# Two layers of latent attention, gated delta rule, convolution and gated feed-forward

A Trainium2 kernel in Tile, and a series of changes to it. Each change is traced through the code, then its result is given.

The kernel keeps 256 tokens of width 2048 in `xs` as two chunks of 128 partitions and runs `DEPTH` = 2 layers over them. `dense` streams weights by DMA into `wpool`, splits the weights into a high and a low F32R part, takes activations already split the same way, and accumulates three products per step in PSUM tiles of tag `acc`. Each layer has a gated delta rule in two directions, latent attention with rotary positions and a 31-tap convolution branch, which meet in `w_out`, followed by a gated feed-forward. Scratch comes from 66 slots of 2 KiB under tag `u`, from double-buffered small tiles tagged by name, and from four PSUM banks of tag `tp`. Tile derives the semaphores and slot releases from the accesses to each tile.

## The inputs

The reference program's inputs, by name, type and shape:

~~~text
x: float32 [1, 256, 2048]
positions: int32 [1, 256]
pre_mix_norm: float32 [2, 2048]
w_in: float32 [2, 2048, 4176]
q_a_norm: float32 [2, 512]
w_uq: float32 [2, 512, 1536]
kv_a_norm: float32 [2, 512]
w_ukv: float32 [2, 512, 2048]
conv_dw_w: float32 [2, 31, 1, 512]
conv_dw_b: float32 [2, 512]
conv_ln_g: float32 [2, 512]
conv_ln_b: float32 [2, 512]
gdn_conv_w: float32 [2, 5, 1, 1536]
gdn_a_log: float32 [2, 2, 4]
gdn_dt_bias: float32 [2, 2, 4]
gdn_out_norm: float32 [2, 128]
w_out: float32 [2, 2048, 2048]
post_mix_norm: float32 [2, 2048]
pre_ffn_norm: float32 [2, 2048]
w_gate: float32 [2, 2048, 5632]
w_up: float32 [2, 2048, 5632]
w_down: float32 [2, 5632, 2048]
post_ffn_norm: float32 [2, 2048]
~~~

## The kernel

This version passes the check below.

~~~python
import math
from contextlib import ExitStack
import concourse.bass as bass
import concourse.tile as tile
from concourse import mybir
from concourse.masks import make_identity
from concourse._compat import with_exitstack
F32 = mybir.dt.float32
F32R = mybir.dt.float32r
I32 = mybir.dt.int32
AF = mybir.ActivationFunctionType
ALU = mybir.AluOpType
AX = mybir.AxisListType
P = 128
EPS = 1e-6
DM = 2048
SEQ = 256
NT = 2
DEPTH = 2
DFF = 5632
NH = 8
GH = 4
CONVW = 31
SHORT = 5
ATT_SCALE = 192 ** -0.5
MAGIC = 12582912.0
C_CQ, C_CKV, C_KR, C_A, C_G = 0, 512, 1024, 1088, 1600
C_GQ, C_GK, C_GV, C_GZ, C_AB = 2112, 2624, 3136, 3648, 4160
@with_exitstack
def kernel_body(
    ctx: ExitStack,
    tc: tile.TileContext,
    x, positions, pre_mix_norm, w_in, q_a_norm, w_uq, kv_a_norm, w_ukv,
    conv_dw_w, conv_dw_b, conv_ln_g, conv_ln_b, gdn_conv_w, gdn_a_log, gdn_dt_bias,
    gdn_out_norm, w_out, post_mix_norm, pre_ffn_norm, w_gate, w_up, w_down,
    post_ffn_norm, inv_freq, out,
):
    nc = tc.nc
    act, dve, pe, pool, sync = nc.scalar, nc.vector, nc.tensor, nc.gpsimd, nc.sync
    const = ctx.enter_context(tc.tile_pool(name="const", bufs=1))
    upool = ctx.enter_context(tc.tile_pool(name="upool", bufs=66))
    wpool = ctx.enter_context(tc.tile_pool(name="wpool", bufs=3))
    small = ctx.enter_context(tc.tile_pool(name="small", bufs=2))
    psa = ctx.enter_context(tc.tile_pool(name="psa", bufs=4, space=bass.MemoryType.PSUM))
    psb = ctx.enter_context(tc.tile_pool(name="psb", bufs=4, space=bass.MemoryType.PSUM))
    def U(dt=F32):
        return upool.tile([P, 512], dt, tag="u", name="u")
    def TP():
        return psb.tile([P, 512], F32, tag="tp", name="tp")
    def SM(n, tag=None):
        return small.tile([P, n], F32, tag=tag or f"sm{n}", name="sm")
    def v3(ap, a):
        return ap.rearrange("p (a b) -> p a b", a=a)
    def bc(ap, axis, n):
        ap = ap.unsqueeze(axis)
        shp = list(ap.shape)
        shp[axis] = n
        return ap.broadcast_to(shp)
    xs = const.tile([P, NT, DM], F32, name="xs")
    for c in range(4):
        for t in range(NT):
            sync.dma_start(xs[:, t, c * 512:(c + 1) * 512],
                           x[t * P:(t + 1) * P, c * 512:(c + 1) * 512])
    ident = const.tile([P, P], F32, name="ident")
    make_identity(nc, ident)
    NV = 53
    vec_list = [(pre_mix_norm, 16), (pre_ffn_norm, 16), (q_a_norm, 4), (kv_a_norm, 4),
                (conv_ln_g, 4), (conv_ln_b, 4), (conv_dw_b, 4), (gdn_out_norm, 1)]
    voff = {}
    vrows = U()
    r0 = 0
    for l in range(DEPTH):
        for i, (ap, n) in enumerate(vec_list):
            act.dma_start(vrows[r0:r0 + n, 0:P], ap[l].rearrange("(c p) -> c p", p=P))
            voff[(l, i)] = r0
            r0 += n
    for l in range(DEPTH):
        act.dma_start(vrows[0:4 * CONVW, (1 + l) * P:(2 + l) * P],
                      conv_dw_w[l].rearrange("j o (c p) -> (j o c) p", p=P))
    for l in range(DEPTH):
        act.dma_start(vrows[60 * l:60 * l + 60, 3 * P:4 * P],
                      gdn_conv_w[l].rearrange("j o (c p) -> (j o c) p", p=P))
    cols = const.tile([P, 4, P], F32, name="cols")
    vps = TP()
    for i, n in enumerate((NV * DEPTH, 4 * CONVW, 4 * CONVW, 60 * DEPTH)):
        pe.transpose(vps[:, i * P:i * P + n], vrows[0:n, i * P:(i + 1) * P], ident[0:n, 0:n])
        dve.tensor_copy(out=cols[:, i, 0:n], in_=vps[:, i * P:i * P + n])
    def vcol(l, i, c):
        o = voff[(l, i)] + c
        return cols[:, 0, o:o + 1]
    PRE_MIX, PRE_FFN, QA, KVA, LNG, LNB, DWB, ONORM = range(8)
    ones = const.tile([P, P], F32, name="ones")
    pool.memset(ones, 1.0)
    def masked(dst, src, pattern, base, cm):
        pool.affine_select(out=dst, in_=src, pattern=pattern, compare_op=ALU.is_ge, fill=0.0,
                           base=base, channel_multiplier=cm)
    incl = const.tile([P, 2, P], F32, name="incl")
    masked(incl[:, 0], ones, [[1, P]], 0, -1)
    masked(incl[:, 1], ones, [[-1, P]], 0, 1)
    sfx = const.tile([P, 2, P], F32, name="sfx")
    masked(sfx[:, 0], ones, [[-1, P]], -1, 1)
    masked(sfx[:, 1], ones, [[1, P]], -1, -1)
    half = v3(U()[:, 0:256], 2)
    masked(half[:, 0], ones, [[0, P]], 63, -1)
    masked(half[:, 1], ones, [[0, P]], -64, 1)
    cen = const.tile([P, 2, P], F32, name="cen")
    dve.tensor_tensor(out=cen, in0=incl, in1=half, op=ALU.subtract)
    lim = const.tile([P, 2, P], F32, name="lim")
    dve.tensor_scalar(out=lim, in0=incl, scalar1=1e30, scalar2=-1e5, op0=ALU.mult, op1=ALU.add)
    LV = [1, 2, 4, 8, 16, 32, 64]
    lvm = const.tile([P, len(LV), 2, P], F32, name="lvm")
    pool.memset(lvm, 0.0)
    for k, s in enumerate(LV):
        nb = P // (2 * s)
        o4 = ones.rearrange("p (n h s) -> p n h s", n=nb, h=2)
        m0 = lvm[:, k, 0].rearrange("p (n h s) -> p n h s", n=nb, h=2)
        m1 = lvm[:, k, 1].rearrange("p (n h s) -> p n h s", n=nb, h=2)
        masked(m0[:, :, 1, :], o4[:, :, 1, :], [[-2 * s, nb], [0, s]], 0, 1)
        masked(m0[:, :, 1, :], m0[:, :, 1, :], [[2 * s, nb], [0, s]], s - 1, -1)
        masked(m1[:, :, 0, :], o4[:, :, 0, :], [[-2 * s, nb], [0, s]], -s, 1)
        masked(m1[:, :, 0, :], m1[:, :, 0, :], [[2 * s, nb], [0, s]], 2 * s - 1, -1)
    posi = const.tile([P, NT], I32, name="posi")
    act.dma_start(posi, positions.rearrange("o (t p) -> p (o t)", p=P))
    invb = const.tile([P, 32], F32, name="invb")
    act.dma_start(invb, inv_freq.rearrange("(o n) -> o n", o=1).broadcast_to([P, 32]))
    posf = const.tile([P, NT], F32, name="posf")
    dve.tensor_copy(out=posf, in_=posi)
    ang = U()[:, 0:64]
    kk = U()[:, 0:64]
    for t in range(NT):
        dve.tensor_scalar(out=ang[:, t * 32:(t + 1) * 32], in0=invb, scalar1=posf[:, t:t + 1],
                          scalar2=None, op0=ALU.mult)
    dve.tensor_scalar(out=kk, in0=ang, scalar1=1.0 / (2 * math.pi), scalar2=MAGIC,
                      op0=ALU.mult, op1=ALU.add)
    dve.tensor_scalar(out=kk, in0=kk, scalar1=-MAGIC, scalar2=None, op0=ALU.add)
    two_pi = 2 * math.pi
    parts = []
    rest = two_pi
    for bits in (5, 13, 21):
        q = math.floor(rest * 2 ** bits) / 2 ** bits
        parts.append(q)
        rest -= q
    parts.append(rest)
    for q in parts:
        dve.scalar_tensor_tensor(out=ang, in0=kk, scalar=-q, in1=ang, op0=ALU.mult, op1=ALU.add)
    tab = const.tile([P, 2, NT, 32], F32, name="tab")
    tabf = tab.rearrange("p s t n -> p s (t n)")
    dve.tensor_copy(out=tabf[:, 1], in_=ang)
    dve.tensor_scalar(out=tabf[:, 0], in0=ang, scalar1=math.pi / 2, scalar2=None, op0=ALU.add)
    wr = U()[:, 0:128]
    wr3 = v3(wr, 2)
    for sgn in (1.0, -1.0):
        dve.tensor_scalar(out=wr3, in0=tabf, scalar1=sgn, scalar2=math.pi, op0=ALU.mult,
                          op1=ALU.is_gt)
        dve.scalar_tensor_tensor(out=tabf, in0=wr3, scalar=-sgn * two_pi, in1=tabf,
                                 op0=ALU.mult, op1=ALU.add)
    pi32 = 3.1415925
    dve.tensor_scalar(out=tabf, in0=tabf, scalar1=pi32, scalar2=-pi32, op0=ALU.min, op1=ALU.max)
    act.activation(out=tabf, in_=tabf, func=AF.Sin)
    cosT, sinT = tab[:, 0], tab[:, 1]
    alog = const.tile([P, DEPTH, 8], F32, name="alog")
    dtb = const.tile([P, DEPTH, 8], F32, name="dtb")
    for l in range(DEPTH):
        act.dma_start(alog[:, l], gdn_a_log[l].rearrange("d h -> (d h)").unsqueeze(0).broadcast_to([P, 8]))
        act.dma_start(dtb[:, l], gdn_dt_bias[l].rearrange("d h -> (d h)").unsqueeze(0).broadcast_to([P, 8]))
    ealog = const.tile([P, DEPTH, 8], F32, name="ealog")
    act.activation(out=ealog, in_=alog, func=AF.Exp)
    one_c = ones[:, 0:1]
    def rsqrt(v, mul, eps, n, tag):
        w = SM(n, f"rsw{n}")
        y = SM(n, tag + "y")
        t = SM(n, f"rst{n}")
        dve.tensor_scalar(out=w, in0=v, scalar1=mul, scalar2=eps, op0=ALU.mult, op1=ALU.add)
        dve.tensor_scalar(out=y.bitcast(I32), in0=w.bitcast(I32), scalar1=1, scalar2=None,
                          op0=ALU.logical_shift_right)
        dve.tensor_scalar(out=y.bitcast(I32), in0=y.bitcast(I32), scalar1=-1,
                          scalar2=0x5F3759DF, op0=ALU.mult, op1=ALU.add)
        for _ in range(3):
            dve.tensor_tensor(out=t, in0=y, in1=y, op=ALU.mult)
            dve.scalar_tensor_tensor(out=t, in0=t, scalar=-0.5, in1=w, op0=ALU.mult, op1=ALU.mult)
            dve.scalar_tensor_tensor(out=y, in0=t, scalar=1.5, in1=y, op0=ALU.add, op1=ALU.mult)
        return y
    def hilo(hi, lo, src):
        act.copy(out=hi, in_=src)
        dve.tensor_tensor(out=lo, in0=src, in1=hi.bitcast(F32), op=ALU.subtract)
    def hilo_col(hi, lo, src, col):
        act.activation(out=hi, in_=src, func=AF.Identity, scale=col)
        dve.scalar_tensor_tensor(out=lo, in0=src, scalar=col, in1=hi.bitcast(F32),
                                 op0=ALU.mult, op1=ALU.subtract)
    def dense(lhs, ks, n, load, evac, first=None, ch=2):
        acc = [psa.tile([P, 512], F32, tag="acc", name="acc") for _ in range(NT)]
        for u in range(0, len(ks), ch):
            kc = ks[u:u + ch]
            m = len(kc)
            ws = wpool.tile([P, 1024], F32, tag="ws", name="ws", bufs=4)
            wv = ws[:, 0:m * n].rearrange("p (c n) -> p c n", c=m)
            load(wv, kc[0], m)
            wh = wpool.tile([P, 1024], F32R, tag="wh", name="wh")
            wl = wpool.tile([P, 1024], F32R, tag="wl", name="wl")
            hilo(wh[:, 0:m * n], wl[:, 0:m * n], ws[:, 0:m * n])
            for c, k in enumerate(kc):
                i = u + c
                rh = wh[:, c * n:(c + 1) * n]
                rl = wl[:, c * n:(c + 1) * n]
                for t in range(NT):
                    xh, xl = lhs(k, t)
                    o = acc[t][:, 0:n]
                    pe.matmul(o, xh, rh, start=(i == 0), stop=False)
                    pe.matmul(o, xl, rh, start=False, stop=False)
                    pe.matmul(o, xh, rl, start=False, stop=(i == len(ks) - 1))
        for t in range(NT):
            evac(t, acc[t][:, 0:n])
    def wload(w, n0, n):
        def load(dst, k0, m):
            sync.dma_start(dst, w[k0 * P:(k0 + m) * P, n0:n0 + n].rearrange("(c p) n -> p c n", p=P))
        return load
    def norm_T(src, ncp, l, vi):
        tiles = []
        for cp in range(ncp):
            ps = TP()
            for c in range(2):
                for t in range(NT):
                    pe.transpose(ps[:, c * 256 + t * P:c * 256 + (t + 1) * P],
                                 src(2 * cp + c, t), ident)
            hi, lo = U(F32R), U(F32R)
            for c in range(2):
                s = slice(c * 256, (c + 1) * 256)
                hilo_col(hi[:, s], lo[:, s], ps[:, s], vcol(l, vi, 2 * cp + c))
            tiles.append((hi, lo))
        return tiles
    def pair_lhs(tiles):
        def lhs(k, t):
            hi, lo = tiles[k // 2]
            o = (k % 2) * 256 + t * P
            return hi[:, o:o + P], lo[:, o:o + P]
        return lhs
    def row_rstd(l, name):
        ssq = SM(NT, "xssq")
        for t in range(NT):
            part = SM(4, "xpart")
            for c in range(4):
                junk = U()
                act.activation(out=junk, in_=xs[:, t, c * 512:(c + 1) * 512], func=AF.Square,
                               accum_out=part[:, c:c + 1])
            dve.tensor_reduce(out=ssq[:, t:t + 1], in_=part, axis=AX.X, op=ALU.add)
        return rsqrt(ssq, 1.0 / DM, EPS, NT, name)
    def residual(parts, ssqp, rname):
        for t in range(NT):
            ssq = SM(1, "rssq")
            dve.tensor_reduce(out=ssq, in_=ssqp[t], axis=AX.X, op=ALU.add)
            r = rsqrt(ssq, 1.0 / DM, EPS, 1, rname)
            for c in range(4):
                xv = xs[:, t, c * 512:(c + 1) * 512]
                dve.scalar_tensor_tensor(out=xv, in0=parts[(c, t)], scalar=r[:, 0:1], in1=xv,
                                         op0=ALU.mult, op1=ALU.add)
    wb = {}
    def post_weight(ap, l):
        w = [U() for _ in range(4)]
        for c in range(4):
            sync.dma_start(w[c], ap[l, c * 512:(c + 1) * 512].unsqueeze(0).broadcast_to([P, 512]))
        return w
    for l in range(DEPTH):
        hT = norm_T(lambda c, t: xs[:, t, c * P:(c + 1) * P], 8, l, PRE_MIX)
        hl = pair_lhs(hT)
        rx = row_rstd(l, "rx")
        K16 = list(range(16))
        kr0 = U()
        gab = SM(32, "gab")
        def load_misc(dst, k0, m):
            rows = w_in[l, k0 * P:(k0 + m) * P]
            sync.dma_start(dst[:, :, 0:64], rows[:, C_KR:C_KR + 64].rearrange("(c p) n -> p c n", p=P))
            sync.dma_start(dst[:, :, 64:80], rows[:, C_AB:C_AB + 16].rearrange("(c p) n -> p c n", p=P))
        def ev_misc(t, ps):
            act.activation(out=kr0[:, t * 64:(t + 1) * 64], in_=ps[:, 0:64], func=AF.Identity,
                           scale=rx[:, t:t + 1])
            dve.tensor_scalar(out=gab[:, t * 16:(t + 1) * 16], in0=ps[:, 64:80],
                              scalar1=rx[:, t:t + 1], scalar2=None, op0=ALU.mult)
        dense(hl, K16, 80, load_misc, ev_misc, ch=8)
        def proj(n0, func=AF.Identity):
            o = [U(), U()]
            def ev(t, ps):
                act.activation(out=o[t], in_=ps, func=func, scale=rx[:, t:t + 1])
            dense(hl, K16, 512, wload(w_in[l], n0, 512), ev)
            return o
        gqn = proj(C_GQ)
        gkn = proj(C_GK)
        gvn = proj(C_GV)
        def rotate(dst, src, cs, sn):
            a = src.shape[1]
            u1, u2 = U()[:, 0:128], U()[:, 0:128]
            u1v = v3(u1, 4)[:, 0:2 * a].rearrange("p (a h) n -> p a h n", h=2)
            u2v = v3(u2, 4)[:, 0:2 * a].rearrange("p (a h) n -> p a h n", h=2)
            s4 = src.rearrange("p a (h n) -> p a h n", h=2)
            dve.tensor_tensor(out=u1v, in0=s4, in1=bc(cs, 2, 2), op=ALU.mult)
            dve.tensor_tensor(out=u2v, in0=s4, in1=bc(sn, 2, 2), op=ALU.mult)
            dve.tensor_tensor(out=dst[:, :, 0:32], in0=u1v[:, :, 0], in1=u2v[:, :, 1], op=ALU.subtract)
            dve.tensor_tensor(out=dst[:, :, 32:64], in0=u1v[:, :, 1], in1=u2v[:, :, 0], op=ALU.add)
        krr = U()
        krr3 = krr[:, 0:256].rearrange("p (t r n) -> p t r n", t=NT, r=2)
        rotate(krr3[:, :, 0], v3(kr0[:, 0:128], 2), cosT, sinT)
        dve.tensor_copy(out=krr3[:, :, 1], in_=krr3[:, :, 0])
        krT = U()
        ps = TP()
        for t in range(NT):
            pe.transpose(ps[:, t * P:(t + 1) * P], krr[:, t * P:(t + 1) * P], ident)
        act.copy(out=krT[:, 0:256], in_=ps[:, 0:256])
        gab5 = gab.rearrange("p (t d k h) -> p t d k h", t=NT, d=2, k=2)
        xa = SM(16, "xa")
        xa4 = xa.rearrange("p (t d h) -> p t d h", t=NT, d=2)
        dve.tensor_tensor(out=xa4, in0=gab5[:, :, :, 0], in1=bc(dtb[:, l].rearrange("p (d h) -> p d h", d=2), 1, NT), op=ALU.add)
        nax = SM(16, "nax")
        dve.scalar_tensor_tensor(out=nax, in0=xa, scalar=-1.0, in1=xa, op0=ALU.mult, op1=ALU.min)
        act.activation(out=nax, in_=nax, func=AF.Exp)
        act.activation(out=nax, in_=nax, func=AF.Ln, bias=one_c)
        dve.scalar_tensor_tensor(out=xa, in0=xa, scalar=0.0, in1=nax, op0=ALU.max, op1=ALU.add)
        gg = SM(16, "gg")
        dve.scalar_tensor_tensor(out=v3(gg, NT), in0=v3(xa, NT), scalar=-1.0,
                                 in1=bc(ealog[:, l], 1, NT), op0=ALU.mult, op1=ALU.mult)
        gg4 = gg.rearrange("p (t d h) -> p t d h", t=NT, d=2)
        beta = SM(16, "beta")
        be4 = beta.rearrange("p (t d h) -> p t d h", t=NT, d=2)
        dve.tensor_scalar(out=be4, in0=gab5[:, :, :, 1], scalar1=-1.0, scalar2=80.0,
                          op0=ALU.mult, op1=ALU.min)
        act.activation(out=beta, in_=beta, func=AF.Exp)
        dve.tensor_scalar(out=beta, in0=beta, scalar1=1.0, scalar2=None, op0=ALU.add)
        dve.reciprocal(out=beta, in_=beta)
        gps = TP()
        gp5 = gps[:, 0:48].rearrange("p (d k t h) -> p d k t h", d=2, k=3, t=NT)
        for d in range(2):
            for k, m in enumerate((cen, incl, sfx)):
                pe.matmul(gp5[:, d, k], m[:, d], gg4[:, :, d], start=True, stop=True)
        gcs = SM(48, "gcs")
        dve.tensor_copy(out=gcs, in_=gps[:, 0:48])
        gcs5 = gcs.rearrange("p (d k t h) -> p d k t h", d=2, k=3, t=NT)
        egs = SM(32, "egs")
        act.activation(out=v3(egs, 2), in_=v3(gcs, 2)[:, :, 8:24], func=AF.Exp)
        eg5 = egs.rearrange("p (d k t h) -> p d k t h", d=2, k=2, t=NT)
        def short_conv(nat, base):
            outs = [U(), U()]
            for cp in range(2):
                src = U()
                ps = TP()
                for c in range(2):
                    for t in range(NT):
                        hc = 2 * cp + c
                        pe.transpose(ps[:, c * 256 + t * P:c * 256 + (t + 1) * P],
                                     nat[t][:, hc * P:(hc + 1) * P], ident)
                act.copy(out=src, in_=ps)
                for c in range(2):
                    ci = base + 2 * cp + c
                    for n, j in enumerate((2, 0, 1, 3, 4)):
                        off = j - 2
                        lo, hi = max(0, -off), min(SEQ, SEQ - off)
                        wc = cols[:, 3, 60 * l + 12 * j + ci:60 * l + 12 * j + ci + 1]
                        o = outs[cp][:, c * 256 + lo:c * 256 + hi]
                        i = src[:, c * 256 + lo + off:c * 256 + hi + off]
                        if n == 0:
                            dve.tensor_scalar(out=o, in0=i, scalar1=wc, scalar2=None, op0=ALU.mult)
                        else:
                            dve.scalar_tensor_tensor(out=o, in0=i, scalar=wc, in1=o,
                                                     op0=ALU.mult, op1=ALU.add)
                act.activation(out=outs[cp], in_=outs[cp], func=AF.Silu)
            return outs
        qT = short_conv(gqn, 0)
        kT = short_conv(gkn, 4)
        vT = short_conv(gvn, 8)
        def hsl(tl, h, t):
            return tl[h // 2][:, (h % 2) * 256 + t * P:(h % 2) * 256 + (t + 1) * P]
        nps = TP()
        for i, tl in enumerate((qT, kT)):
            for cp in range(2):
                sq = U()
                act.activation(out=sq, in_=tl[cp], func=AF.Square)
                for c in range(2):
                    for t in range(NT):
                        j = i * 8 + t * 4 + 2 * cp + c
                        pe.matmul(nps[:, 2 * j:2 * j + 2], sq[:, c * 256 + t * P:c * 256 + (t + 1) * P],
                                  ones[:, 0:2], start=True, stop=True)
        nss = SM(16, "nss")
        dve.tensor_copy(out=nss, in_=nps[:, 0:32].rearrange("p (n b) -> p n b", b=2)[:, :, 0])
        rn = rsqrt(nss, 1.0, EPS, 16, "rn")
        rq = rn[:, 0:8]
        rk = rn[:, 8:16]
        vn_ = [U(), U()]
        kd = [U(), U()]
        kdec = SM(8, "kdec")
        for t in range(NT):
            dve.tensor_tensor(out=kdec[:, t * 4:t * 4 + 4], in0=eg5[:, t, 1, t], in1=rk[:, t * 4:t * 4 + 4],
                              op=ALU.mult)
            ps = TP()
            for h in range(GH):
                pe.transpose(ps[:, h * P:(h + 1) * P], hsl(vT, h, t), ident)
            act.copy(out=vn_[t], in_=ps)
            ps = TP()
            for h in range(GH):
                pe.transpose(ps[:, h * P:(h + 1) * P], hsl(kT, h, t), ident)
            dve.tensor_tensor(out=v3(kd[t], 4), in0=v3(ps, 4), in1=bc(kdec[:, t * 4:t * 4 + 4], 2, P),
                              op=ALU.mult)
        for cp in range(2):
            ps = TP()
            for c in range(2):
                for t in range(NT):
                    j = t * 4 + 2 * cp + c
                    pe.matmul(ps[:, c * 256 + t * P:c * 256 + (t + 1) * P],
                              rk[:, j:j + 1].broadcast_to([P, P]), ident, start=True, stop=True)
            dve.tensor_tensor(out=kT[cp], in0=kT[cp], in1=ps, op=ALU.mult)
        osb = [U(), U()]
        negc = SM(32, "negc")
        dve.tensor_scalar(out=negc, in0=egs, scalar1=-1.0, scalar2=None, op0=ALU.mult)
        neg5 = negc.rearrange("p (d k t h) -> p d k t h", d=2, k=2, t=NT)
        for h in range(GH):
            M = [(d, t) for d in range(2) for t in range(NT)]
            pg = TP()
            for i, (d, t) in enumerate(M):
                pe.matmul(pg[:, i * P:(i + 1) * P], gg4[:, t, d, h:h + 1].broadcast_to([P, P]), cen[:, d],
                          start=True, stop=True)
            D = U()
            for i, (d, t) in enumerate(M):
                dve.scalar_tensor_tensor(out=D[:, i * P:(i + 1) * P], in0=pg[:, i * P:(i + 1) * P],
                                         scalar=gcs5[:, d, 0, t, h:h + 1], in1=lim[:, d],
                                         op0=ALU.subtract, op1=ALU.min)
            act.activation(out=D, in_=D, func=AF.Exp)
            kq = TP()
            for t in range(NT):
                pe.matmul(kq[:, t * P:(t + 1) * P], hsl(kT, h, t), hsl(kT, h, t), start=True, stop=True)
                pe.matmul(kq[:, (2 + t) * P:(3 + t) * P], hsl(kT, h, t), hsl(qT, h, t), start=True, stop=True)
            pb = TP()
            for i, (d, t) in enumerate(M):
                pe.matmul(pb[:, i * P:(i + 1) * P], be4[:, t, d, h:h + 1].broadcast_to([P, P]), ident,
                          start=True, stop=True)
            Pm, B = U(), U()
            dve.tensor_tensor(out=v3(Pm, 2), in0=v3(D, 2), in1=bc(kq[:, 256:512], 1, 2), op=ALU.mult)
            dve.tensor_tensor(out=v3(B, 2), in0=v3(D, 2), in1=bc(kq[:, 0:256], 1, 2), op=ALU.mult)
            dve.tensor_tensor(out=B, in0=B, in1=pb, op=ALU.mult)
            B4 = B.rearrange("p (d t n) -> p d t n", d=2, t=NT)
            R, L = U(), U()
            for k, s in enumerate(LV):
                bo = U()
                for d in range(2):
                    pool.tensor_tensor(out=v3(bo, 4)[:, 2 * d:2 * d + 2], in0=B4[:, d],
                                       in1=bc(lvm[:, k, d], 1, NT), op=ALU.mult)
                if k == 0:
                    dve.tensor_tensor(out=v3(R, 4), in0=bc(ident, 1, 4), in1=v3(bo, 4), op=ALU.subtract)
                    ps = TP()
                    for i in range(4):
                        pe.transpose(ps[:, i * P:(i + 1) * P], R[:, i * P:(i + 1) * P], ident)
                    act.copy(out=L, in_=ps)
                    continue
                ps = TP()
                for i in range(4):
                    sl = slice(i * P, (i + 1) * P)
                    pe.matmul(ps[:, sl], bo[:, sl], L[:, sl], start=True, stop=True)
                X = U()
                act.copy(out=X, in_=ps)
                pr = TP()
                for i in range(4):
                    sl = slice(i * P, (i + 1) * P)
                    pe.matmul(pr[:, sl], X[:, sl], R[:, sl], start=True, stop=True)
                if s < 64:
                    pl = TP()
                    for i in range(4):
                        sl = slice(i * P, (i + 1) * P)
                        pe.matmul(pl[:, sl], R[:, sl], X[:, sl], start=True, stop=True)
                    dve.tensor_tensor(out=L, in0=L, in1=pl, op=ALU.subtract)
                dve.tensor_tensor(out=R, in0=R, in1=pr, op=ALU.subtract)
            for i, (d, t) in enumerate(M):
                act.activation(out=R[:, i * P:(i + 1) * P], in_=R[:, i * P:(i + 1) * P],
                               func=AF.Identity, scale=be4[:, t, d, h:h + 1])
            hs = slice(h * P, (h + 1) * P)
            vw = U()
            ps = TP()
            for d in range(2):
                m = 2 * d + d
                pe.matmul(ps[:, d * P:(d + 1) * P], R[:, m * P:(m + 1) * P], vn_[d][:, hs], start=True, stop=True)
            dve.tensor_copy(out=vw[:, 0:256], in_=ps[:, 0:256])
            S = U()
            for d in range(2):
                pe.matmul(ps[:, (2 + d) * P:(3 + d) * P], kd[d][:, hs], vw[:, d * P:(d + 1) * P],
                          start=True, stop=True)
            act.copy(out=S[:, 0:256], in_=ps[:, 256:512])
            ps = TP()
            for d in range(2):
                t = 1 - d
                pe.matmul(ps[:, d * P:(d + 1) * P], hsl(kT, h, t), S[:, d * P:(d + 1) * P], start=True, stop=True)
                pe.matmul(ps[:, (2 + d) * P:(3 + d) * P], hsl(qT, h, t), S[:, d * P:(d + 1) * P], start=True, stop=True)
            for d in range(2):
                t = 1 - d
                dve.scalar_tensor_tensor(out=S[:, (2 + d) * P:(3 + d) * P], in0=ps[:, d * P:(d + 1) * P],
                                         scalar=neg5[:, d, 0, t, h:h + 1], in1=vn_[t][:, hs],
                                         op0=ALU.mult, op1=ALU.add)
            qs = U()
            for d in range(2):
                t = 1 - d
                act.activation(out=qs[:, t * P:(t + 1) * P], in_=ps[:, (2 + d) * P:(3 + d) * P],
                               func=AF.Identity, scale=eg5[:, d, 0, t, h:h + 1])
            ps = TP()
            for d in range(2):
                m = 2 * d + 1 - d
                pe.matmul(ps[:, d * P:(d + 1) * P], R[:, m * P:(m + 1) * P], S[:, (2 + d) * P:(3 + d) * P],
                          start=True, stop=True)
            dve.tensor_copy(out=vw[:, 256:512], in_=ps[:, 0:256])
            ps = TP()
            for t in range(NT):
                for d in range(2):
                    m = 2 * d + t
                    vsl = vw[:, d * P:(d + 1) * P] if t == d else vw[:, (2 + d) * P:(3 + d) * P]
                    pe.matmul(ps[:, t * P:(t + 1) * P], Pm[:, m * P:(m + 1) * P], vsl,
                              start=(d == 0), stop=(d == 1))
            for t in range(NT):
                dve.tensor_tensor(out=osb[t][:, hs], in0=qs[:, t * P:(t + 1) * P], in1=ps[:, t * P:(t + 1) * P],
                                  op=ALU.add)
        def latent(n0, nm):
            o = [U(), U()]
            ssq = SM(NT, nm + "s")
            def ev(t, ps):
                dve.tensor_scalar(out=o[t], in0=ps, scalar1=rx[:, t:t + 1], scalar2=None, op0=ALU.mult)
                junk = U()
                act.activation(out=junk, in_=o[t], func=AF.Square, accum_out=ssq[:, t:t + 1])
            dense(hl, K16, 512, wload(w_in[l], n0, 512), ev)
            r = rsqrt(ssq, 1.0 / 512, EPS, NT, nm)
            return o, r
        cq, r_q = latent(C_CQ, "lq")
        cqT = norm_T(lambda c, t: cq[t][:, c * P:(c + 1) * P], 2, l, QA)
        ckv, r_kv = latent(C_CKV, "lk")
        ckvT = norm_T(lambda c, t: ckv[t][:, c * P:(c + 1) * P], 2, l, KVA)
        gate = proj(C_G, AF.Sigmoid)
        glu = [U(), U()]
        def ev_a(t, ps):
            dve.scalar_tensor_tensor(out=glu[t], in0=ps, scalar=rx[:, t:t + 1], in1=gate[t],
                                     op0=ALU.mult, op1=ALU.mult)
        dense(hl, K16, 512, wload(w_in[l], C_A, 512), ev_a)
        gz = proj(C_GZ, AF.Silu)
        def tok_lhs(tl):
            def lhs(c, t):
                hi, lo = tl[t]
                return hi[:, c * P:(c + 1) * P], lo[:, c * P:(c + 1) * P]
            return lhs
        ossq = SM(8, "ossq")
        for t in range(NT):
            sq = U()
            act.activation(out=sq, in_=osb[t], func=AF.Square)
            dve.tensor_reduce(out=ossq[:, t * 4:t * 4 + 4], in_=v3(sq, 4), axis=AX.X, op=ALU.add)
        rq2 = SM(8, "rq2")
        dve.tensor_tensor(out=rq2, in0=rq, in1=rq, op=ALU.mult)
        dve.tensor_tensor(out=ossq, in0=ossq, in1=rq2, op=ALU.mult)
        ro = rsqrt(ossq, 1.0 / (128.0 * 128.0), EPS, 8, "ro")
        dve.tensor_scalar(out=rq2, in0=rq, scalar1=128.0 ** -0.5, scalar2=None, op0=ALU.mult)
        dve.tensor_tensor(out=ro, in0=ro, in1=rq2, op=ALU.mult)
        ocT = []
        for t in range(NT):
            dve.tensor_tensor(out=v3(osb[t], 4), in0=v3(osb[t], 4), in1=bc(ro[:, t * 4:t * 4 + 4], 2, P), op=ALU.mult)
            dve.tensor_tensor(out=osb[t], in0=osb[t], in1=gz[t], op=ALU.mult)
            ps = TP()
            for h in range(GH):
                pe.transpose(ps[:, h * P:(h + 1) * P], osb[t][:, h * P:(h + 1) * P], ident)
            hi, lo = U(F32R), U(F32R)
            hilo_col(hi, lo, ps, vcol(l, ONORM, 0))
            ocT.append((hi, lo))
        yacc = []
        for cp in range(2):
            src = U()
            ps = TP()
            for c in range(2):
                for t in range(NT):
                    hc = 2 * cp + c
                    pe.transpose(ps[:, c * 256 + t * P:c * 256 + (t + 1) * P],
                                 glu[t][:, hc * P:(hc + 1) * P], ident)
            act.copy(out=src, in_=ps)
            y = U()
            order = [15] + [j for j in range(CONVW) if j != 15]
            for n, j in enumerate(order):
                off = j - 15
                lo, hi = max(0, -off), min(SEQ, SEQ - off)
                for c in range(2):
                    ci = 2 * cp + c
                    wc = cols[:, 1 + l, 4 * j + ci:4 * j + ci + 1]
                    o = y[:, c * 256 + lo:c * 256 + hi]
                    i = src[:, c * 256 + lo + off:c * 256 + hi + off]
                    if n == 0:
                        dve.tensor_scalar(out=o, in0=i, scalar1=wc, scalar2=vcol(l, DWB, ci),
                                          op0=ALU.mult, op1=ALU.add)
                    else:
                        dve.scalar_tensor_tensor(out=o, in0=i, scalar=wc, in1=o, op0=ALU.mult, op1=ALU.add)
            yacc.append(y)
        yn = []
        for t in range(NT):
            ps = TP()
            for c in range(4):
                pe.transpose(ps[:, c * P:(c + 1) * P],
                             yacc[c // 2][:, (c % 2) * 256 + t * P:(c % 2) * 256 + (t + 1) * P], ident)
            st = SM(6, "bnst")
            dve.bn_stats(out=st, in_=ps)
            mv = SM(2, "bnmv")
            dve.bn_aggr(out=mv, in_=st)
            r = rsqrt(mv[:, 1:2], 1.0, EPS, 1, "ln")
            o = U()
            dve.tensor_scalar(out=o, in0=ps, scalar1=mv[:, 0:1], scalar2=r[:, 0:1],
                              op0=ALU.subtract, op1=ALU.mult)
            yn.append(o)
        obT = []
        for cp in range(2):
            ps = TP()
            for c in range(2):
                for t in range(NT):
                    hc = 2 * cp + c
                    pe.transpose(ps[:, c * 256 + t * P:c * 256 + (t + 1) * P],
                                 yn[t][:, hc * P:(hc + 1) * P], ident)
            f = U()
            for c in range(2):
                ci = 2 * cp + c
                act.activation(out=f[:, c * 256:(c + 1) * 256], in_=ps[:, c * 256:(c + 1) * 256],
                               func=AF.Silu, scale=vcol(l, LNG, ci), bias=vcol(l, LNB, ci))
            hi, lo = U(F32R), U(F32R)
            hilo(hi, lo, f)
            obT.append((hi, lo))
        oaT = []
        ql, kvl = pair_lhs(cqT), pair_lhs(ckvT)
        for hp in range(NH // 2):
            qn = [U(), U()]
            kv = [U(), U()]
            def ev_q(t, ps):
                act.activation(out=qn[t][:, 0:384], in_=ps, func=AF.Identity, scale=r_q[:, t:t + 1])
            def ev_kv(t, ps):
                act.activation(out=kv[t], in_=ps, func=AF.Identity, scale=r_kv[:, t:t + 1])
            dense(ql, list(range(4)), 384, wload(w_uq[l], 384 * hp, 384), ev_q)
            dense(kvl, list(range(4)), 512, wload(w_ukv[l], 512 * hp, 512), ev_kv)
            qr = U()
            for t in range(NT):
                q3 = v3(qn[t][:, 0:384], 2)
                rotate(v3(qr[:, t * P:(t + 1) * P], 2), q3[:, :, 128:192],
                       bc(cosT[:, t], 1, 2), bc(sinT[:, t], 1, 2))
            qT_, kT_, qrT = U(), U(), U()
            ps, ps2 = TP(), TP()
            for i in range(2):
                for t in range(NT):
                    sl = slice(i * 256 + t * P, i * 256 + (t + 1) * P)
                    pe.transpose(ps[:, sl], qn[t][:, i * 192:i * 192 + P], ident)
                    pe.transpose(ps2[:, sl], kv[t][:, i * 256:i * 256 + P], ident)
            act.copy(out=qT_, in_=ps)
            act.copy(out=kT_, in_=ps2)
            ps = TP()
            for t in range(NT):
                pe.transpose(ps[:, t * P:(t + 1) * P], qr[:, t * P:(t + 1) * P], ident)
            act.copy(out=qrT[:, 0:256], in_=ps[:, 0:256])
            ohi, olo = U(F32R), U(F32R)
            for i in range(2):
                rs = slice(64 * i, 64 * i + 64)
                ps = TP()
                for t in range(NT):
                    o = ps[:, t * 256:(t + 1) * 256]
                    pe.matmul(o, qT_[:, i * 256 + t * P:i * 256 + (t + 1) * P], kT_[:, i * 256:(i + 1) * 256],
                              start=True, stop=False)
                    pe.matmul(o, qrT[rs, t * P:(t + 1) * P], krT[rs, 0:256], start=False, stop=True)
                mx = SM(2, "mx")
                dve.tensor_reduce(out=mx, in_=v3(ps, 2), axis=AX.X, op=ALU.max)
                dve.tensor_scalar(out=mx, in0=mx, scalar1=-ATT_SCALE, scalar2=None, op0=ALU.mult)
                pr = U()
                sm = SM(2, "sume")
                for t in range(NT):
                    act.activation(out=pr[:, t * 256:(t + 1) * 256], in_=ps[:, t * 256:(t + 1) * 256],
                                   func=AF.Exp, scale=ATT_SCALE, bias=mx[:, t:t + 1],
                                   accum_out=sm[:, t:t + 1])
                dve.reciprocal(out=sm, in_=sm)
                for t in range(NT):
                    dve.tensor_scalar(out=pr[:, t * 256:(t + 1) * 256], in0=pr[:, t * 256:(t + 1) * 256],
                                      scalar1=sm[:, t:t + 1], scalar2=None, op0=ALU.mult)
                ps = TP()
                for kt in range(NT):
                    for t in range(NT):
                        pe.transpose(ps[:, kt * 256 + t * P:kt * 256 + (t + 1) * P],
                                     pr[:, t * 256 + kt * P:t * 256 + (kt + 1) * P], ident)
                pT = U()
                dve.tensor_copy(out=pT, in_=ps)
                ps = TP()
                for kt in range(NT):
                    pe.matmul(ps[:, 0:256], kv[kt][:, i * 256 + P:(i + 1) * 256],
                              pT[:, kt * 256:(kt + 1) * 256], start=(kt == 0), stop=(kt == 1))
                hilo(ohi[:, i * 256:(i + 1) * 256], olo[:, i * 256:(i + 1) * 256], ps[:, 0:256])
            oaT.append((ohi, olo))
        wpm = post_weight(post_mix_norm, l)
        la, lb, lc = pair_lhs(oaT), pair_lhs(obT), tok_lhs(ocT)
        def lmix(k, t):
            return la(k, t) if k < 8 else lb(k - 8, t) if k < 12 else lc(k - 12, t)
        def out_proj(lhs, nk, w, wpm, first=None):
            parts = {}
            ssqp = [SM(4, "ssqp0"), SM(4, "ssqp1")]
            for nb in range(4):
                parts[(nb, 0)], parts[(nb, 1)] = U(), U()
                def ev(t, ps):
                    junk = U()
                    act.activation(out=junk, in_=ps, func=AF.Square, accum_out=ssqp[t][:, nb:nb + 1])
                    dve.tensor_tensor(out=parts[(nb, t)], in0=ps, in1=wpm[nb],
                                      op=ALU.mult)
                dense(lhs, nk, 512, wload(w, nb * 512, 512), ev)
            return parts, ssqp
        parts, ssqp = out_proj(lmix, K16, w_out[l], wpm)
        residual(parts, ssqp, "rm")
        h2 = norm_T(lambda c, t: xs[:, t, c * P:(c + 1) * P], 8, l, PRE_FFN)
        h2l = pair_lhs(h2)
        rf = row_rstd(l, "rf")
        hid = {}
        for fb in range(11):
            sg = [U(), U()]
            hn = [U(), U()]
            def ev_g(t, ps):
                act.activation(out=sg[t], in_=ps, func=AF.Silu, scale=rf[:, t:t + 1])
            def ev_u(t, ps):
                dve.scalar_tensor_tensor(out=hn[t], in0=ps, scalar=rf[:, t:t + 1], in1=sg[t],
                                         op0=ALU.mult, op1=ALU.mult)
                pt = TP()
                for c in range(4):
                    pe.transpose(pt[:, c * P:(c + 1) * P], hn[t][:, c * P:(c + 1) * P], ident)
                hi, lo = U(F32R), U(F32R)
                hilo(hi, lo, pt)
                hid[(fb, t)] = (hi, lo)
            dense(h2l, K16, 512, wload(w_gate[l], fb * 512, 512), ev_g)
            dense(h2l, K16, 512, wload(w_up[l], fb * 512, 512), ev_u)
        def hlhs(k, t):
            hi, lo = hid[(k // 4, t)]
            return hi[:, (k % 4) * P:(k % 4 + 1) * P], lo[:, (k % 4) * P:(k % 4 + 1) * P]
        wpf = post_weight(post_ffn_norm, l)
        parts, ssqp = out_proj(hlhs, list(range(44)), w_down[l], wpf)
        residual(parts, ssqp, "rd")
    for t in range(NT):
        for c in range(4):
            sync.dma_start(out[t * P:(t + 1) * P, c * 512:(c + 1) * 512], xs[:, t, c * 512:(c + 1) * 512])
_INS = ["x", "positions", "pre_mix_norm", "w_in", "q_a_norm", "w_uq", "kv_a_norm", "w_ukv",
        "conv_dw_w", "conv_dw_b", "conv_ln_g", "conv_ln_b", "gdn_conv_w", "gdn_a_log",
        "gdn_dt_bias", "gdn_out_norm", "w_out", "post_mix_norm", "pre_ffn_norm", "w_gate",
        "w_up", "w_down", "post_ffn_norm"]
def kernel(**inputs):
    import numpy as _np
    import concourse.bacc as _bacc
    import concourse.tile as _tile
    from concourse import mybir as _mybir
    from concourse.bass_utils import run_bass_kernel_spmd as _run
    nc = _bacc.Bacc("TRN2", target_bir_lowering=False, num_devices=1)
    arrays, args = {}, []
    arrs = [(name, _np.ascontiguousarray(inputs[name])) for name in _INS]
    arrs[0] = ("x", arrs[0][1].reshape(SEQ, DM))
    expo = _np.arange(0, 64, 2, dtype=_np.float32) / _np.float32(64)
    freq = _np.float32(1) / _np.power(10000.0, expo.astype(_np.float64)).astype(_np.float32)
    arrs.append(("inv_freq", _np.ascontiguousarray(freq, dtype=_np.float32)))
    for name, a in arrs:
        arrays[f"in_{name}_dram"] = a
        args.append(nc.dram_tensor(f"in_{name}_dram", a.shape, _mybir.dt.from_np(a.dtype), kind="ExternalInput").ap())
    args.append(nc.dram_tensor("out_0_dram", (SEQ, DM), _mybir.dt.float32, kind="ExternalOutput").ap())
    with _tile.TileContext(nc) as tc:
        kernel_body(tc, *args)
    r = _run(nc, [arrays], core_ids=[0])
    return r.results[0]["out_0_dram"].reshape(1, SEQ, DM)
~~~

## The check

Each version is built for the chip and then run in the instruction-level simulator with its race detector on. The run must end, and the outputs must be finite and agree with the reference within bounds. A version can fail by a data race (a PSUM bank conflict among them), a semaphore race, a deadlock, NaN or inf, wrong values, a read of memory that it has not written, or a refusal by the build. The simulator fills memory that was never written with NaN and refuses most reads of bytes that still belong to an earlier tile. Tile gives a tile its slot at its first write; tiles of one tag take their slots in the order in which the code first writes them, while other ready work may be reordered; a deadlock over slots is found when the kernel is built.

## Change 1, to the kernel above

~~~diff
--- before.py
+++ after.py
@@ -125,8 +125,8 @@
     act.dma_start(invb, inv_freq.rearrange("(o n) -> o n", o=1).broadcast_to([P, 32]))
     posf = const.tile([P, NT], F32, name="posf")
     dve.tensor_copy(out=posf, in_=posi)
-    ang = U()[:, 0:64]
-    kk = U()[:, 0:64]
+    ang = SM(64)
+    kk = SM(64)
     for t in range(NT):
         dve.tensor_scalar(out=ang[:, t * 32:(t + 1) * 32], in0=invb, scalar1=posf[:, t:t + 1],
                           scalar2=None, op0=ALU.mult)
@@ -147,7 +147,7 @@
     tabf = tab.rearrange("p s t n -> p s (t n)")
     dve.tensor_copy(out=tabf[:, 1], in_=ang)
     dve.tensor_scalar(out=tabf[:, 0], in0=ang, scalar1=math.pi / 2, scalar2=None, op0=ALU.add)
-    wr = U()[:, 0:128]
+    wr = SM(128)
     wr3 = v3(wr, 2)
     for sgn in (1.0, -1.0):
         dve.tensor_scalar(out=wr3, in0=tabf, scalar1=sgn, scalar2=math.pi, op0=ALU.mult,
~~~

The change takes the rotary scratch tiles `ang`, `kk` and `wr` from the `small` pool through `SM` instead of slicing `upool` tiles. Two things are to be checked: whether `ang` and `kk`, both of tag `sm64`, hold separate slots for as long as both are live, and whether SBUF holds the added `sm64` and `sm128` slots beside the other pools.

`SM` uses `tag=tag or f"sm{n}"`, so `ang` and `kk` share tag `sm64` and `wr` gets `sm128`. Every other `SM` call names its own tag, and `small` has `bufs=2`. Two tiles therefore meet two slots. `ang` lives until the `dve.tensor_scalar` that writes `tabf[:, 0]`, `kk` until the last step of `for q in parts`, and neither needs the other's slot.

For the space, count bytes per partition. The existing tags of `small`, each tile rounded up to 32 bytes, come to 1984, or 3968 with two slots. `sm64` adds 2 × 256 and `sm128` adds 2 × 512, giving 5504. Moving tiles out of `upool` frees nothing, since its 66 slots of 2048 bytes stay: 135168. `wpool` holds ten tiles of 4096: 40960. `const` holds `xs` at 16384, `lvm` at 7168 and 8064 more: 31616. These three sum to 207744.

The Trainium skill, in "SBUF — State Buffer", gives 224 KiB less 16 KiB of descriptor scratch, 212992 bytes. At most 5248 remain, so the 5504 of `small` cannot be placed.

Verdict: the build refuses it.

Result: the version was refused by the build.

~~~text
ValueError: Not enough space for pool "small" with 5.375 kb per partition, max_allocated=0 in MemoryType.SB. There was 4.96875 kb per partition left
  Pool allocated at kernel.py:43
  line 749, in kernel: kernel_body(tc, *args)
~~~

## Change 2, to the kernel above

~~~diff
--- before.py
+++ after.py
@@ -492,7 +492,7 @@
             for d in range(2):
                 t = 1 - d
                 act.activation(out=qs[:, t * P:(t + 1) * P], in_=ps[:, (2 + d) * P:(3 + d) * P],
-                               func=AF.Identity, scale=eg5[:, d, 0, t, h:h + 1])
+                               func=AF.Identity, scale=eg5[:, d, 1, t, h:h + 1])
             ps = TP()
             for d in range(2):
                 m = 2 * d + 1 - d
~~~

The change scales the query's readout of the carried state, written to `qs`, by index 1 of `eg5`'s third axis instead of index 0. Two things are to be checked: whether the `eg5` entry used is each query token's decay from the chunk boundary in direction `d`, and whether `qs` and the `neg5` term in `S` decay the same carried state by the same factor.

`pe.matmul(gp5[:, d, k], m[:, d], gg4[:, :, d], start=True, stop=True)` runs `m` through `(cen, incl, sfx)`. A matmul gives `lhsT.T @ rhs` (the Trainium skill, "TensorE: Matmul & The Clock Gate"), so row i sums `m[p, i]` times `gg` at p. `egs` keeps columns `8:24` of each 24, which makes index 0 of `eg5` `incl` and index 1 `sfx`. For `d` = 0 `incl` keeps p ≤ i and `sfx` keeps p > i; for `d` = 1 the order is mirrored. The first half of `S` is the state at the end of chunk `d`, read by chunk `t = 1 - d`, so the decay from the boundary is `incl`. Index 1 gives the decay beyond the reader: with `d` = 0, token 127 of chunk 1 gets exp(0) = 1, as if nothing had decayed.

The key term still uses `neg5[:, d, 0, t, h:h + 1]`, the `incl` sum. One carried state is thus decayed by two different factors. `gg` is never positive, so everything stays finite, but `osb` adds the wrongly weighted `qs` and the output leaves the reference.

Verdict: it gives wrong values.

Result: the version gave wrong values.

~~~text
output 0 (1, 256, 2048): relative error 2.200e-01 (under 2e-2 is asked for); farthest at (0, 0, 1683): 12.476800918579102 for -25.614917755126953
~~~

## Change 3, to the kernel above

This one passes the check and is taken as given; a later change starts from it.

~~~diff
--- before.py
+++ after.py
@@ -26,6 +26,11 @@
 MAGIC = 12582912.0
 C_CQ, C_CKV, C_KR, C_A, C_G = 0, 512, 1024, 1088, 1600
 C_GQ, C_GK, C_GV, C_GZ, C_AB = 2112, 2624, 3136, 3648, 4160
+BOOST = 600
+_DBG = None
+def _dbg(nc, name, ap):
+    if _DBG is not None:
+        _DBG(nc, name, ap)
 @with_exitstack
 def kernel_body(
     ctx: ExitStack,
@@ -125,8 +130,8 @@
     act.dma_start(invb, inv_freq.rearrange("(o n) -> o n", o=1).broadcast_to([P, 32]))
     posf = const.tile([P, NT], F32, name="posf")
     dve.tensor_copy(out=posf, in_=posi)
-    ang = U()[:, 0:64]
-    kk = U()[:, 0:64]
+    ang = SM(64)
+    kk = SM(64)
     for t in range(NT):
         dve.tensor_scalar(out=ang[:, t * 32:(t + 1) * 32], in0=invb, scalar1=posf[:, t:t + 1],
                           scalar2=None, op0=ALU.mult)
@@ -158,6 +163,8 @@
     dve.tensor_scalar(out=tabf, in0=tabf, scalar1=pi32, scalar2=-pi32, op0=ALU.min, op1=ALU.max)
     act.activation(out=tabf, in_=tabf, func=AF.Sin)
     cosT, sinT = tab[:, 0], tab[:, 1]
+    _dbg(nc, "cos", cosT)
+    _dbg(nc, "sin", sinT)
     alog = const.tile([P, DEPTH, 8], F32, name="alog")
     dtb = const.tile([P, DEPTH, 8], F32, name="dtb")
     for l in range(DEPTH):
@@ -324,6 +331,8 @@
         act.activation(out=beta, in_=beta, func=AF.Exp)
         dve.tensor_scalar(out=beta, in0=beta, scalar1=1.0, scalar2=None, op0=ALU.add)
         dve.reciprocal(out=beta, in_=beta)
+        _dbg(nc, f"g{l}", gg)
+        _dbg(nc, f"beta{l}", beta)
         gps = TP()
         gp5 = gps[:, 0:48].rearrange("p (d k t h) -> p d k t h", d=2, k=3, t=NT)
         for d in range(2):
@@ -509,6 +518,8 @@
             for t in range(NT):
                 dve.tensor_tensor(out=osb[t][:, hs], in0=qs[:, t * P:(t + 1) * P], in1=ps[:, t * P:(t + 1) * P],
                                   op=ALU.add)
+        for t in range(NT):
+            _dbg(nc, f"go{l}{t}", osb[t])
         def latent(n0, nm):
             o = [U(), U()]
             ssq = SM(NT, nm + "s")
@@ -613,6 +624,7 @@
             hi, lo = U(F32R), U(F32R)
             hilo(hi, lo, f)
             obT.append((hi, lo))
+            _dbg(nc, f"ob{l}{cp}", f)
         oaT = []
         ql, kvl = pair_lhs(cqT), pair_lhs(ckvT)
         for hp in range(NH // 2):
@@ -695,6 +707,8 @@
             return parts, ssqp
         parts, ssqp = out_proj(lmix, K16, w_out[l], wpm)
         residual(parts, ssqp, "rm")
+        for t in range(NT):
+            _dbg(nc, f"xmid{l}{t}", xs[:, t])
         h2 = norm_T(lambda c, t: xs[:, t, c * P:(c + 1) * P], 8, l, PRE_FFN)
         h2l = pair_lhs(h2)
         rf = row_rstd(l, "rf")
~~~

## Change 4, on top of change 3

This one passes the check and is taken as given; later changes start from it.

~~~diff
--- before.py
+++ after.py
@@ -130,8 +130,8 @@
     act.dma_start(invb, inv_freq.rearrange("(o n) -> o n", o=1).broadcast_to([P, 32]))
     posf = const.tile([P, NT], F32, name="posf")
     dve.tensor_copy(out=posf, in_=posi)
-    ang = SM(64)
-    kk = SM(64)
+    ang = U()[:, 0:64]
+    kk = U()[:, 0:64]
     for t in range(NT):
         dve.tensor_scalar(out=ang[:, t * 32:(t + 1) * 32], in0=invb, scalar1=posf[:, t:t + 1],
                           scalar2=None, op0=ALU.mult)
~~~

## Change 5, on top of change 4

~~~diff
--- before.py
+++ after.py
@@ -495,7 +495,7 @@
             for d in range(2):
                 t = 1 - d
                 dve.scalar_tensor_tensor(out=S[:, (2 + d) * P:(3 + d) * P], in0=ps[:, d * P:(d + 1) * P],
-                                         scalar=neg5[:, d, 0, t, h:h + 1], in1=vn_[t][:, hs],
+                                         scalar=neg5[:, d, 1, t, h:h + 1], in1=vn_[t][:, hs],
                                          op0=ALU.mult, op1=ALU.add)
             qs = U()
             for d in range(2):
~~~

The change scales the key's readout of the carried state, subtracted from `vn_` to form the second half of `S`, by index 1 of `neg5` instead of index 0. Two things are to be checked: whether the `neg5` entry used is minus each key token's decay from the chunk boundary in direction `d`, and whether this term and `qs` apply the same decay to the carried state.

`negc` is `egs` times -1, and `egs` is the exponential of columns `8:24` in each direction's 24 sums. Those sums come from the matmuls over `(cen, incl, sfx)`, so index 0 of `neg5` is built on `incl` and index 1 on `sfx`. With `d` = 0, `masked(incl[:, 0], ones, [[1, P]], 0, -1)` keeps p ≤ i, and `masked(sfx[:, 0], ones, [[-1, P]], -1, 1)` keeps p > i. The key at token i of chunk `t = 1 - d` reads a state left at the end of chunk `d`, so its decay runs from the chunk's first token through i, the `incl` sum. Index 1 sums the tokens after i: token 127 subtracts the state undecayed, and token 0 applies the `gg` of 127 later tokens.

`qs` keeps `eg5[:, d, 0, t, h:h + 1]`, so key and query now decay one state differently. The wrong second half of `S` goes through `R` into `vw[:, 256:512]`, and `Pm` carries that into `osb[t]` wherever `t` differs from `d`. Both decay factors lie within 1 in size, so the outputs are finite and wrong.

Verdict: it gives wrong values.

Result: the version gave wrong values.

~~~text
output 0 (1, 256, 2048): relative error 1.331e-01 (under 2e-2 is asked for); farthest at (0, 0, 874): 6.61207389831543 for 34.859676361083984
~~~

## Change 6, on top of change 4

~~~diff
--- before.py
+++ after.py
@@ -495,13 +495,13 @@
             for d in range(2):
                 t = 1 - d
                 dve.scalar_tensor_tensor(out=S[:, (2 + d) * P:(3 + d) * P], in0=ps[:, d * P:(d + 1) * P],
-                                         scalar=neg5[:, d, 0, t, h:h + 1], in1=vn_[t][:, hs],
+                                         scalar=neg5[:, d, 1, t, h:h + 1], in1=vn_[t][:, hs],
                                          op0=ALU.mult, op1=ALU.add)
             qs = U()
             for d in range(2):
                 t = 1 - d
                 act.activation(out=qs[:, t * P:(t + 1) * P], in_=ps[:, (2 + d) * P:(3 + d) * P],
-                               func=AF.Identity, scale=eg5[:, d, 0, t, h:h + 1])
+                               func=AF.Identity, scale=eg5[:, d, 1, t, h:h + 1])
             ps = TP()
             for d in range(2):
                 m = 2 * d + 1 - d
~~~

The change scales both readouts of the carried state, the key term in `S` and the query term in `qs`, by index 1 of `neg5` and `eg5` instead of index 0. Two things are to be checked: whether the sums behind that index run from the chunk boundary to the reading token, and whether `kdec` and the readout factor together span exactly the writing token to the reading token.

Index 1 of `eg5`, and of its negative `neg5`, comes from the third matmul of `(cen, incl, sfx)`, because `egs` keeps only columns `8:24` of each direction's 24. For `d` = 0, `sfx` keeps p > i, and for `d` = 1 it keeps p < i: in both directions the tokens still to come after i. The readers sit in chunk `t = 1 - d`, entered from chunk `d`, so the sum from the boundary to the reader is the `incl` one at index 0. The index used now sums the other side of the reader.

`kdec` takes `eg5[:, t, 1, t]`, where `sfx` is right: a key written at s in chunk `d` decays over the tokens after s to the chunk's end. For `d` = 0 the span to a reader i must be s+1 to 127 of chunk 0, then 0 to i of chunk 1. With `sfx` in the readout the second part is i+1 to 127 of chunk 1. Tokens 0 to i are skipped and later ones counted.

Both readouts agree with each other, yet `vw[:, 256:512]` and `qs` both carry a wrongly decayed state into `osb`, and the output's values are wrong.

Verdict: it gives wrong values.

Result: the version gave wrong values.

~~~text
output 0 (1, 256, 2048): relative error 1.743e-01 (under 2e-2 is asked for); farthest at (0, 0, 1683): 12.447199821472168 for -25.61495590209961
~~~
